# A change to a kernel

A Trainium2 kernel in raw Bass. Each change is traced through the code before it is run; then its result is given, and at the end why.

## The inputs

From the reference program:

~~~python
D_MODEL = 2048
BATCH = 1
SEQ = 512
DEPTH = 1
DEC_BATCH = 8
DEC_SEQ = 8
PAST_LEN = 2048
PAGE_SIZE = 128
A_WINDOWS = (128, 512, 2048)
A_DILATIONS = (1, 4, 16)
A_GROUPS = 3
A_HEADS = 8
A_HEAD_DIM = 128
A_WIDTH = A_HEADS * A_HEAD_DIM
A_QBLOCK = 128
ATT_SCALE = A_HEAD_DIM ** -0.5
SSM_D_INNER = D_MODEL
SSM_HEAD_DIM = 64
SSM_HEADS = SSM_D_INNER // SSM_HEAD_DIM
SSM_GROUPS = 8
SSM_D_STATE = 128
SSM_CONV_W = 4
SSM_CHUNK = 128
SSM_CONV_DIM = SSM_D_INNER + 2 * SSM_GROUPS * SSM_D_STATE
QKV_WIDTH = A_GROUPS * A_WIDTH
IN_SPLITS = (QKV_WIDTH, QKV_WIDTH, QKV_WIDTH, A_WIDTH, SSM_D_INNER, SSM_CONV_DIM, SSM_HEADS, D_MODEL, D_MODEL)
IN_WIDTH = sum(IN_SPLITS)
NORM_EPS = 1e-6
kernel_name = "hybrid_dilated_attn_ssd_step"
_drawn_inputs = setup_inputs
def setup_inputs(seed: int = 0) -> dict:
    key = jax.random.key(seed)
    ks = jax.random.split(key, 24)
    f32 = jnp.float32
    def nrm(k, shape, s):
        return jax.random.normal(k, shape, f32) * s
    wb = [min(w, PAST_LEN) for w in A_WINDOWS]
    kv_shape = lambda n: (DEPTH, DEC_BATCH, n, 2, A_HEADS, A_HEAD_DIM)
    dt0 = jnp.exp(jax.random.uniform(ks[15], (DEPTH, SSM_HEADS), f32, np.log(1e-3), np.log(1e-1)))
    return {
        "x_prompt": nrm(ks[0], (BATCH, SEQ, D_MODEL), 1.0),
        "x_sample": nrm(ks[1], (DEC_BATCH, DEC_SEQ, D_MODEL), 1.0),
        "cache_a_w128": nrm(ks[2], kv_shape(wb[0]), 1.0),
        "cache_a_w512": nrm(ks[3], kv_shape(wb[1]), 1.0),
        "cache_a_w2048": nrm(ks[4], kv_shape(wb[2]), 1.0),
        "state_conv": nrm(ks[5], (DEPTH, DEC_BATCH, SSM_CONV_W - 1, SSM_CONV_DIM), 1.0),
        "state_ssm": nrm(ks[6], (DEPTH, DEC_BATCH, SSM_HEADS, SSM_HEAD_DIM, SSM_D_STATE), 0.1),
        "c_prompt": nrm(ks[7], (BATCH, D_MODEL), 1.0),
        "c_sample": nrm(ks[8], (DEC_BATCH, D_MODEL), 1.0),
        "w_ada": nrm(ks[9], (DEPTH, D_MODEL, 3 * D_MODEL), 0.2 * D_MODEL ** -0.5),
        "b_ada": nrm(ks[10], (DEPTH, 3 * D_MODEL), 0.01),
        "g_pre": 1.0 + nrm(ks[11], (DEPTH, D_MODEL), 0.05),
        "g_post": 1.0 + nrm(ks[12], (DEPTH, D_MODEL), 0.05),
        "w_in": nrm(ks[13], (DEPTH, D_MODEL, IN_WIDTH), D_MODEL ** -0.5),
        "conv_w": nrm(ks[14], (DEPTH, SSM_CONV_W, SSM_CONV_DIM), SSM_CONV_W ** -0.5),
        "conv_b": nrm(ks[16], (DEPTH, SSM_CONV_DIM), 0.01),
        "dt_bias": dt0 + jnp.log(-jnp.expm1(-dt0)),
        "a_log": jnp.log(jax.random.uniform(ks[17], (DEPTH, SSM_HEADS), f32, 1.0, 16.0)),
        "d_skip": 1.0 + nrm(ks[18], (DEPTH, SSM_HEADS), 0.05),
        "g_ssm": 1.0 + nrm(ks[19], (DEPTH, SSM_D_INNER), 0.05),
        "w_o_a": nrm(ks[20], (DEPTH, A_WIDTH, D_MODEL), A_WIDTH ** -0.5),
        "w_o_b": nrm(ks[21], (DEPTH, SSM_D_INNER, D_MODEL), SSM_D_INNER ** -0.5),
        "w_o": nrm(ks[22], (DEPTH, D_MODEL, D_MODEL), D_MODEL ** -0.5),
    }
def setup_inputs(seed=0):
    import zlib
    import numpy as np
    out = dict(_drawn_inputs(seed))
    spreads = {}
    factors = {'g_post': 8.0, 'conv_b': 3.402, 'd_skip': 8.0, 'g_ssm': 8.0, 'w_o_a': 4.46}
    for name, (base, spread) in spreads.items():
        noise = np.random.default_rng([zlib.crc32(name.encode()), seed]).standard_normal(out[name].shape)
        drawn = base * np.exp(spread * noise) if base else spread * noise
        out[name] = __import__('jax').numpy.asarray(drawn.astype(out[name].dtype))
    for name, factor in factors.items():
        out[name] = (out[name] * factor).astype(out[name].dtype)
    return out
~~~

## The kernel

This version passes the check below. Parts that the changes do not touch are left out, as marked.

~~~python
from contextlib import ExitStack
import concourse.bass as bass
from concourse import mybir
F32 = mybir.dt.float32
F32R = mybir.dt.float32r
ACT = mybir.ActivationFunctionType
ALU = mybir.AluOpType
AX = mybir.AxisListType.X
ds = bass.ds
P = 128
D = 2048
KT = D // P
SEQ = 512
NB = 8
NT = 8
SAMP = NB * NT
TOK = SEQ + SAMP
NSEQ = 1 + NB
GROUPS = ((128, 1), (512, 4), (2048, 16))
H = 8
E = 128
AW = H * E
# ... lines 23 to 33 left out
HALF = TOK // 2
# ... lines 35 to 37 left out
MASK0 = SEQ + 3
SETS = [(2, c, (c,)) for c in range(8)] + [(1, c, (c, c + 4)) for c in range(4)] + [(0, 0, tuple(range(8)))]
NSETS = len(SETS)
def shape_constants():
# ... lines 42 to 63 left out
    seg[:, 0:SEQ:P] = 0
    seg[:, SEQ:TOK:NT] = 0
# ... lines 66 to 71 left out
    def sb(self, name, shape, dt=F32):
        return self.ctx.enter_context(self.nc.sbuf_tensor(name, shape, dt))
    def ps(self, name, shape=(P, 512)):
        return self.ctx.enter_context(self.nc.psum_tensor(name, list(shape), F32))
    def sem(self, name):
        if not self.sems:
            self.ctx.callback(self.nc.all_engine_barrier)
            self.ctx.callback(lambda: self.nc.clear_and_free_semaphores(self.sems))
        self.sems.append(self.nc.alloc_semaphore(name=name))
        return self.sems[-1]
    def prime(self, sems):
        engines = (self.nc.sync, self.nc.gpsimd, self.nc.scalar, self.nc.tensor, self.nc.vector)
        for i, sem in enumerate(sems):
            engines[i % len(engines)].sem_inc(sem, 1)
        self.nc.all_engine_barrier()
HEADS0 = 3 * H
UNITS = ([("q", g, h) for g in range(3) for h in range(H)]
         + [(kind, g, h) for h in range(H) for kind, g in
            (("k", 0), ("k", 1), ("k", 2), ("v", 0), ("v", 1), ("v", 2), ("z", 0))]
         + [("p", 0, n) for n in range(16, 64)] + [("t", 0, 0)] + [("r", 0, n) for n in range(32)])
NU1 = len(UNITS)
# ... lines 93 to 95 left out
for _u in range(NU1):
# ... lines 97 to 100 left out
def unit_cols(u):
    kind, g, n = UNITS[u]
    if kind in "qkv":
        return "qkv".index(kind) * QKV + g * AW + n * E, P
    if kind == "z":
        return COL_ZA + n * E, P
    if kind == "p":
        return COL_ZB + (n - 16) * P, P
    if kind == "t":
        return COL_DT, SH
    return COL_R + n * P, P
TO_PROJ = [kind != "v" for kind, _, _ in UNITS]
STORES = [[sum(1 for v in range(u + 1) if v % 2 == c and TO_PROJ[v]) for u in range(NU1)] for c in range(2)]
# ... lines 114 to 116 left out
LAST_DMAS = [{"q": 1, "k": 2, "v": 2}.get(kind, 0) for kind, _, _ in UNITS]
HEAD_OUT = [16 * sum(HEAD_DMAS[:u + 1]) for u in range(NU1)]
LAST_OUT = [16 * sum(LAST_DMAS[:u + 1]) for u in range(NU1)]
DCHUNKS = [(s, c) for s in range(NSETS) for c in range(4)]
GRAINS = [(i, t) for i, (s, c) in enumerate(DCHUNKS) for t in SETS[s][2]]
FIRST = [min(n for n, (i, _) in enumerate(GRAINS) if i == j) for j in range(len(DCHUNKS))]
NGR = len(GRAINS)
NCH = len(DCHUNKS)
ATT0, ATT_HEAD = 65, 20
KEYS0 = 54
NEWK0 = KEYS0 + NGR + 6
SOFT0 = NEWK0 + 6
VALS0 = SOFT0 + 6
NEWV0 = VALS0 + NGR + 1
FOLD0 = NEWV0 + 2
# ... lines 132 to 138 stand in the diff
        ev = m.sb("ev", [P, 2, TOK])
        cT = m.sb("cT", [P, KT, NSEQ])
        fold = m.sb("fold", [P, SAMP])
        small = m.sb("small", [P, 40])
        side = m.sb("side", [P, 18404])
        acc = [m.ps(f"acc{i}", (P, 2, 512)) for i in range(2)]
        ps_t, ps_w, ps_s = m.ps("ps_t"), m.ps("ps_w"), m.ps("ps_s", (P, 1024))
        ssq, root, rstd, eps = small[:, 0:5], small[:, 5:10], small[:, 10:15], small[:, 15:16]
        b1 = small[:, 16:32]
        stat = small[:, 32:36]
        x = side[:, 0:5 * D].rearrange("p (t d) -> p t d", t=5)
# ... lines 150 to 155 left out
        hF = ev
# ... lines 157 to 170 left out
        za = side[:, 16480:16992]
        mprompt = side[:, 16992:16992 + MASK0 + 2 * P]
        tokst = side[:, 17764:18404].rearrange("p (t e) -> p t e", t=5)
        zs = side[:, 10208:10720]
        oS = side[:, 10720:11232]
        c_in, v_in, x_in = m.sem("c_in"), m.sem("v_in"), m.sem("x_in")
        w_in = [m.sem(f"w_in{i}") for i in range(3)]
        c_act, c_t, c_ts, v_t, v_ts = (m.sem(n) for n in ("c_act", "c_t", "c_ts", "v_t", "v_ts"))
        ada_used, eps_set, sq_done, root_done, rstd_done, x_scaled = (
            m.sem(n) for n in ("ada_used", "eps_set", "sq_done", "root_done", "rstd_done", "x_scaled"))
# ... lines 181 to 186 stand in the diff
        mask_in, maskd_in, fold_set = m.sem("mask_in"), m.sem("maskd_in"), m.sem("fold_set")
        q_in, kd_in = [m.sem(f"q_in{i}") for i in range(2)], [m.sem(f"kd_in{i}") for i in range(2)]
        kd_mul, kd_sum, kn_mul, kn_sum = (m.sem(n) for n in ("kd_mul", "kd_sum", "kn_mul", "kn_sum"))
        sm_m, sm_x, sm_e, sm_w, sm_r, sm_p = (m.sem(n) for n in ("sm_m", "sm_x", "sm_e", "sm_w", "sm_r", "sm_p"))
        vd_in, vn_in = [m.sem(f"vd_in{i}") for i in range(2)], m.sem("vn_in")
        vd_mul, vd_sum, vn_mul, vn_sum, o_add = (m.sem(n) for n in ("vd_mul", "vd_sum", "vn_mul", "vn_sum", "o_add"))
        fold_t, zs_in, zs_s, os_g, os_out = (m.sem(n) for n in ("fold_t", "zs_in", "zs_s", "os_g", "os_out"))
        qk_in, va_in, za_in, za_s, oa_out = (m.sem(n) for n in ("qk_in", "va_in", "za_in", "za_s", "oa_out"))
        at_sc, at_m, at_x, at_e, at_i, at_pt, at_pc, at_o, at_on, at_ot, at_g = (
            m.sem(n) for n in ("at_sc", "at_m", "at_x", "at_e", "at_i", "at_pt", "at_pc", "at_o", "at_on", "at_ot", "at_g"))
# ... lines 197 to 201 left out
        STEPS = 4 * H * 5
# ... lines 203 to 209 left out
        def _(sp):
            sp.dma_start(crow[0:1, :], A["c_prompt"]).then_inc(c_in, 16)
            sp.dma_start(crow[1:NSEQ, :], A["c_sample"]).then_inc(c_in, 16)
            sp.dma_start(per["ident"][:, :], A["ident"]).then_inc(c_in, 16)
# ... lines 214 to 233 left out
            def weights(u):
# ... lines 235 to 238 left out
                else:
                    n = unit_cols(u)[0]
# ... lines 241 to 264 left out
            def decode_loads(half):
                if half == KEYS0 - 3:
                    sp.wait_ge(smp_out, LAST_OUT[HEADS0 - 1])
                    sp.wait_ge(gate_out, 16)
                    sp.dma_start(maskd, A["mask_dec"].rearrange("p (t g r) -> p t g r", t=NT, g=3)).then_inc(maskd_in, 16)
                    query_rows(2, 0)
                    query_rows(1, 1)
                for j in range(NCH):
                    if half == KEYS0 + FIRST[j] - 1:
                        key_chunk(j)
                        if j == 33:
# ... lines 276 to 282 stand in the diff
                    sp.wait_ge(kn_mul, 16)
                    query_rows(2, 0)
                if half == SOFT0 + 1:
                    sp.wait_ge(sm_e, NT)
                    for a in range(2):
                        sp.dma_start(dst8[64 * a:64 * a + 64, 3:5, :], dst8[64 - 64 * a:128 - 64 * a, 1:3, :]).then_inc(sm_w, 16)
                for j in range(NCH):
                    if half == VALS0 + FIRST[j] - 1:
                        if j == 0:
                            sp.wait_ge(kn_mul, 24)
# ... lines 293 to 296 left out
                if half == FOLD0 - 2:
                    sp.dma_start(zs.rearrange("p (h t) -> p h t", h=H),
                                 S["projT"][COL_ZA:COL_ZA + AW, SEQ:TOK].rearrange("(h e) t -> e h t", h=H)).then_inc(zs_in, 16)
                if half == FOLD0 + 2:
                    sp.wait_ge(os_g, 1)
                    sp.dma_start(S["oaT"][:, SEQ:TOK].rearrange("(h e) t -> e h t", h=H),
                                 oS.rearrange("p (h t) -> p h t", h=H)).then_inc(os_out, 16)
            def attention_loads(half):
                j = half - ATT0
                for h in range(H):
                    if j == 20 * h - 3:
                        last = HEADS0 + 7 * h + 2
                        sp.wait_ge(stored[0], 16 * STORES[0][last])
                        sp.wait_ge(stored[1], 16 * STORES[1][last])
                        if h:
                            sp.wait_ge(at_sc, 4 * h)
                        sp.dma_start(qk, S["projT"][0:2 * QKV, 0:SEQ].rearrange("(x h e) t -> h e x t", x=6, h=H)[h]).then_inc(qk_in, 16)
                    if j == 20 * h:
                        sp.wait_ge(tok_out, HEAD_OUT[HEADS0 + 7 * h + 5])
# ... lines 316 to 321 left out
                    if j == 20 * h + 4:
                        last = HEADS0 + 7 * h + 6
                        sp.wait_ge(stored[last % 2], 16 * STORES[last % 2][last])
                        if h:
                            sp.wait_ge(oa_out, 16 * h)
                        sp.dma_start(za, S["projT"][COL_ZA + h * E:COL_ZA + (h + 1) * E, 0:SEQ]).then_inc(za_in, 16)
            for u in range(NU1 + 4):
                if u < NU1:
# ... lines 330 to 345 left out
        def _(pool):
# ... lines 347 to 354 left out
            for u in range(NU1):
                cols = unit_cols(u)[1]
                s = SLOT_OF["u", u]
                pool.wait_ge(hi, u + 1)
                nc.gpsimd.tensor_tensor(wl[:, u % 2, :, 0:cols], raw[:, s % 3, :, 0:cols],
                                        wh[:, u % 2, :, 0:cols].bitcast(F32), ALU.subtract).then_inc(lo, 1)
                for _ in range(2 if u < HEADS0 else 1 if 44 <= u < 84 or u >= 101 else 0):
# ... lines 362 to 367 left out
        def _(act):
# ... lines 369 to 372 left out
            nc.scalar.activation(cact, crow, ACT.Silu).then_inc(c_act, 1)
            act.wait_ge(x_in, 80)
            act.wait_ge(c_t, 1)
            for t in range(5):
                n = P if t < 4 else SAMP
                if t:
                    act.wait_ge(sq_done, t)
                nc.scalar.activation(sq[0:n, :], x[0:n, t, :], ACT.Square, accum_out=ssq[0:n, t:t + 1]).then_inc(sq_done, 1)
            act.wait_ge(sq_done, 5)
            act.wait_ge(eps_set, 1)
            nc.scalar.activation(root[:, 0:4], ssq[:, 0:4], ACT.Sqrt, bias=eps, scale=1.0 / D).then_inc(root_done, 1)
# ... lines 384 to 390 stand in the diff
                if u >= 2:
                    act.wait_ge(used, u - 1)
                nc.scalar.activation(wh[:, u % 2, :, 0:cols], raw[:, s % 3, :, 0:cols], ACT.Copy).then_inc(hi, 1)
            def store_rows(u):
                kind, gi, h = UNITS[u]
                n = HEAD_ROWS.index(u)
                act.wait_ge(tok_t, n + 1)
                if n:
                    act.wait_ge(tok_out, HEAD_OUT[u - 1])
                nc.scalar.activation(tokst[:, 0:4, :], ps_t[:, :].rearrange("p (t e) -> p t e", e=E), ACT.Copy).then_inc(tok_c, 1)
# ... lines 401 to 403 left out
                if kind == "v":
                    cols = slice(gi * AW + h * E, gi * AW + (h + 1) * E)
                    act.dma_start(S["kvtok"][:, cols].rearrange("(t p) e -> p t e", p=P), tokst[:, 0:4, :]).then_inc(tok_out, 16)
            def store_samples(u):
# ... lines 408 to 410 left out
                if n:
                    act.wait_ge(smp_out, LAST_OUT[u - 1])
                nc.scalar.activation(tokst[0:SAMP, 4, :], ps_t[0:SAMP, 0:E], ACT.Copy).then_inc(smp_c, 1)
                act.wait_ge(smp_c, n + 1)
                act.dma_start(S["rows"][w].rearrange("(b h) g t e -> h g b t e", h=H)[h, gi], tokst[0:SAMP, 4, :]).then_inc(smp_out, 16)
                if kind != "q":
                    win = GROUPS[gi][0]
                    act.dma_start(newbuf[gi][:, win - NT:win, w - 1, h, :], tokst[0:SAMP, 4, :]).then_inc(smp_out, 16)
            def store_unit(u):
                c, (col, cols) = u % 2, unit_cols(u)
# ... lines 421 to 430 stand in the diff
                if at := step_of(half):
                    h, r, step = at
                    n = 4 * h + r
                    if step == 0:
                        if r == 1:
                            act.wait_ge(za_in, 16 * h + 16)
                            nc.scalar.activation(za, za, ACT.Silu).then_inc(za_s, 1)
                        act.wait_ge(at_x, n + 1)
                        nc.scalar.activation(prow, prow, ACT.Exp, bias=stat[:, 1:2], scale=SCALE, accum_out=stat[:, 2:3]).then_inc(at_e, 1)
                    if step == 2:
# ... lines 441 to 443 left out
                        nc.scalar.activation(pT, ps_s[:, 0:768].rearrange("p (x q) -> p x q", x=6), ACT.Copy).then_inc(at_pc, 1)
                j = half - ATT0 - 3
                if j >= 20 and j % 20 == 0 and j <= 20 * H:
                    h = j // 20 - 1
                    act.wait_ge(at_g, 4 * h + 4)
                    act.dma_start(S["oaT"][h * E:(h + 1) * E, 0:SEQ], za).then_inc(oa_out, 16)
# ... lines 450 to 464 left out
            for u in range(NU1):
                if u + 1 < NU1:
# ... lines 467 to 476 left out
            for c in range(2):
                act.wait_ge(stored[c], 16 * STORES[c][NU1 - 1])
            act.wait_ge(tok_out, HEAD_OUT[NU1 - 1])
            act.wait_ge(smp_out, LAST_OUT[NU1 - 1])
            act.wait_ge(oa_out, 16 * H)
        @block.tensor
        def _(pe):
            ident = per["ident"]
            ps_h = [a[:, :, :].rearrange("p a n -> p (a n)") for a in acc]
# ... lines 486 to 516 left out
                s = SLOT_OF["g", n]
                pe.wait_ge(w_in[s % 3], 16 * (s // 3 + 1))
                if n >= 2:
                    pe.wait_ge(gate_d, n - 1)
                for k in range(KT):
                    mm = nc.tensor.matmul(ps_s[0:NSEQ, (n % 2) * 512:(n % 2) * 512 + P], cT[:, k, :], raw[:, s % 3, k, :],
                                          start=(k == 0), stop=(k == KT - 1))
                mm.then_inc(ada_used, 1)
            def multiply(u, half):
                c, cols = u % 2, unit_cols(u)[1]
                if half == 0:
# ... lines 528 to 539 stand in the diff
                n = HEAD_ROWS.index(u)
                pe.wait_ge(evac, u + 1)
                pe.wait_ge(smp_c, sum(1 for v in LAST_ROWS if v < u))
                for t in range(4):
# ... lines 544 to 550 stand in the diff
                    pe.wait_ge(tok_c, HEAD_ROWS.index(u) + 1)
                nc.tensor.transpose(ps_t[0:SAMP, 0:P], ev[:, u % 2, SEQ:TOK], ident[:, :]).then_inc(smp_t, 1)
            def attention(half):
                if back := back_of(half):
                    n = 4 * back[0] + back[1]
                    pe.wait_ge(at_on, n + 1)
                    nc.tensor.transpose(ps_w[:, 2 * P:3 * P], oN, ident[:, :]).then_inc(at_ot, 1)
                if at := step_of(half):
                    h, r, step = at
                    n = 4 * h + r
                    if step == 0:
# ... lines 562 to 565 left out
                        nc.tensor.matmul(ps_s[:, 0:512], qk[:, 0, r:SEQ:4], qk[:, 3, :], start=True, stop=True)
                        nc.tensor.matmul(ps_s[:, 512:640], qk[:, 1, r:SEQ:4], qk[:, 4, r:SEQ:4], start=True, stop=True)
                        nc.tensor.matmul(ps_s[:, 640:768], qk[:, 2, r:SEQ:4], qk[:, 5, r:SEQ:4], start=True,
# ... lines 569 to 575 left out
                        pe.wait_ge(at_pc, n + 1)
                        if n:
                            pe.wait_ge(at_g, n)
                        if r == 0:
                            pe.wait_ge(va_in, 48 * h + 48)
                        for y in range(6):
                            vt = y if y < 4 else (4 + r if y == 4 else 8 + r)
                            mm = nc.tensor.matmul(ps_w[:, P:2 * P], pT[:, y, :], vP[:, vt, :], start=(y == 0), stop=(y == 5))
                        mm.then_inc(at_o, 1)
            def fold_halves():
                pe.wait_ge(o_add, 4)
# ... lines 587 to 593 stand in the diff
                    token_rows(u - 1)
                attention(2 * u)
                multiply(u, 1)
                if u and u - 1 in LAST_ROWS:
                    sample_rows(u - 1)
                attention(2 * u + 1)
                if 1 <= u <= NGATE:
                    gate(u - 1)
                if u == FOLD0 // 2:
                    pe.wait_ge(smp_c, len(LAST_ROWS))
                    fold_halves()
        @block.vector
        def _(dve):
            TT, TS, TR = nc.vector.tensor_tensor, nc.vector.tensor_scalar, nc.vector.tensor_reduce
            vec = per["vec"]
            dve.wait_ge(c_t, 1)
            nc.vector.tensor_copy(cT[:, :, :], ps_t[:, 0:KT * NSEQ].rearrange("p (k s) -> p k s", s=NSEQ)).then_inc(c_ts, 1)
            TT(fold[:, :], per["ident"][:, 0:SAMP], per["ident"][:, SAMP:P], ALU.add).then_inc(fold_set, 1)
            dve.wait_ge(v_t, 1)
            nc.vector.tensor_copy(vec[:, 0:112], ps_w[:, 0:112]).then_inc(v_ts, 1)
            nc.vector.tensor_copy(vec[:, 112:240], ps_w[:, 128:256]).then_inc(v_ts, 1)
            dve.wait_ge(v_ts, 2)
            TS(b1, vec[:, KT:2 * KT], 1.0, None, ALU.add).then_inc(v_ts, 1)
            dve.wait_ge(v_ts, 3)
            def modulate(n):
                k = n // 2
                dve.wait_ge(ada_used, n + 1)
                src = ps_s[:, (n % 2) * 512:(n % 2) * 512 + NSEQ]
                if n % 2 == 0:
                    TS(mod[:, k, 0:NSEQ], src, vec[:, k:k + 1], None, ALU.add).then_inc(mod_done, 1)
                else:
# ... lines 625 to 631 stand in the diff
                hs = hF[:, k % 2, SEQ:TOK].rearrange("p (b t) -> p b t", t=NT)
                bank = acc[k % 2][:, :, :].rearrange("p a n -> p (a n)")
                psm = bank[:, SEQ:TOK].rearrange("p (b t) -> p b t", t=NT)
                TT(hs, psm, mod[:, k, NSEQ + 1:2 * NSEQ].unsqueeze(2).broadcast_to((P, NB, NT)), ALU.mult).then_inc(h_m, 1)
                TS(hF[:, k % 2, 0:SEQ], bank[:, 0:SEQ], mod[:, k, NSEQ:NSEQ + 1], mod[:, k, 0:1], ALU.mult, ALU.add)
                dve.wait_ge(h_m, k + 1)
                TT(hs, hs, mod[:, k, 1:NSEQ].unsqueeze(2).broadcast_to((P, NB, NT)), ALU.add).then_inc(h_f, 1)
                low(k)
            for k in range(KT):
                modulate(2 * k)
                modulate(2 * k + 1)
# ... lines 643 to 652 left out
            def gate(n):
# ... lines 654 to 656 left out
                TT(grow[:, n * P:(n + 1) * P], ps_s[0:NSEQ, (n % 2) * 512:(n % 2) * 512 + P], bgate[:, n * P:(n + 1) * P],
                   ALU.add).then_inc(gate_d, 1)
            def key_grain(n):
                j, t = GRAINS[n]
                (s, c), first = DCHUNKS[j], FIRST[j] == n
                gi = SETS[s][0]
                if first:
# ... lines 664 to 667 left out
                if j == 48 and first:
# ... lines 669 to 674 left out
                TR(sc[:, t, gi, 16 * c:16 * c + 16], prod.rearrange("p (r e) -> p r e", e=E), AX, ALU.add).then_inc(kd_sum, 1)
            def key_news(gi, n0):
                for t in range(NT):
# ... lines 678 to 685 left out
                    TR(sc[:, t, gi, 64:68], prod[:, 0:512].rearrange("p (r e) -> p r e", e=E), AX, ALU.add).then_inc(kn_sum, 1)
            def value_grain(n):
                j, t = GRAINS[n]
                (s, c), first = DCHUNKS[j], FIRST[j] == n
                gi = SETS[s][0]
                if first:
# ... lines 692 to 699 left out
                TR(og[:, 0 if gi == 2 else 1, t, 32 * c:32 * c + 32], prod.rearrange("p (e r) -> p e r", r=64), AX,
                   ALU.add).then_inc(vd_sum, 1)
            def merge(n):
                if n > 1:
                    dve.wait_ge(o_add, n - 1)
                TT(og[:, 0, :, :], og[:, 0, :, :], og[:, 1, :, :], ALU.add).then_inc(o_add, 1)
                dve.wait_ge(o_add, n)
            def value_news():
# ... lines 708 to 710 left out
                for t in range(NT):
# ... lines 712 to 717 left out
                    TR(og[:, 1, t, :], prod[:, 0:1536].rearrange("p (e n) -> p e n", n=12), AX, ALU.add).then_inc(vn_sum, 1)
# ... lines 719 to 722 left out
            def softmax(half):
                if half == SOFT0 - 1:
                    dve.wait_ge(kn_sum, 24)
                    dve.wait_ge(maskd_in, 16)
                    TT(sc[:, :, :, 0:8], sc[:, :, :, 0:8], maskd[:, :, :, 0:8], ALU.add).then_inc(sm_m, 1)
                    TT(sc[:, :, :, 64:68], sc[:, :, :, 64:68], maskd[:, :, :, 8:12], ALU.add).then_inc(sm_m, 1)
# ... lines 729 to 732 left out
                if half == SOFT0 + 2:
# ... lines 734 to 736 left out
                    TT(dst8[:, 6, :], dst8[:, 1, :], dst8[:, 5, :], ALU.subtract).then_inc(sm_m, 1)
                    TT(dst8[:, 7, :], dst8[:, 3, :], dst8[:, 5, :], ALU.subtract).then_inc(sm_m, 1)
# ... lines 739 to 744 left out
                    TT(dst8[:, 8, :], dst8[:, 8, :], dst8[:, 9, :], ALU.add).then_inc(sm_m, 1)
# ... lines 746 to 754 left out
            def attention(half):
                if at := step_of(half):
                    h, r, step = at
                    n = 4 * h + r
                    if step == 0:
# ... lines 760 to 764 left out
                        TT(prow[:, 0:SEQ], ps_s[:, 0:SEQ], mprompt[:, 3 - r:3 - r + SEQ], ALU.add).then_inc(at_m, 1)
                        TT(prow[:, SEQ:768], ps_s[:, SEQ:768], mprompt[:, MASK0:MASK0 + 2 * P], ALU.add).then_inc(at_m, 1)
# ... lines 767 to 775 left out
                        dve.wait_ge(at_o, n + 1)
                        TS(oN, ps_w[:, P:2 * P], stat[:, 3:4], None, ALU.mult).then_inc(at_on, 1)
                if back := back_of(half):
                    h, r = back
                    dve.wait_ge(at_ot, 4 * h + r + 1)
                    if r == 0:
                        dve.wait_ge(za_s, h + 1)
                    TT(za[:, r:SEQ:4], ps_w[:, 2 * P:3 * P], za[:, r:SEQ:4], ALU.mult).then_inc(at_g, 1)
            def gated():
                dve.wait_ge(fold_t, 1)
                dve.wait_ge(zs_s, 1)
# ... lines 787 to 793 stand in the diff
                    key_grain(half - KEYS0)
                if half == NEWK0:
                    dve.wait_ge(kd_in[0], 16 * (NCH // 2) + 32)
                    key_news(0, 0)
                    key_news(1, 8)
                if half == NEWK0 + 3:
                    dve.wait_ge(q_in[0], 96)
                    key_news(2, 16)
                softmax(half)
                if 0 <= half - VALS0 < NGR:
                    value_grain(half - VALS0)
                if half == NEWV0:
                    value_news()
# ... lines 807 to 812 stand in the diff
        self.nc, self.kt = nc, kt
        self.raw = m.sb(f"w_raw{tag}", [P, slots, kt, BC])
        self.wh = m.sb(f"w_hi{tag}", [P, 2, kt, P], F32R)
        self.wl = m.sb(f"w_lo{tag}", [P, 2, kt, P], F32R)
        self.ev = m.sb(f"ev{tag}", [P, 2, TOK])
        self.acc = [m.ps(f"acc{tag}{i}", (P, 2, 512)) for i in range(2)]
        self.w_in = [m.sem(f"w_in{tag}{i}") for i in range(3)]
        self.hi = m.sem(f"hi_done{tag}")
        self.lo = m.sem(f"lo_done{tag}")
        self.used = m.sem(f"mm_done{tag}")
        self.evac = m.sem(f"evac_done{tag}")
# ... lines 824 to 827 left out
    def high(self, act, slot, uses, c, u, cols=P):
# ... lines 829 to 831 left out
        self.nc.scalar.activation(self.wh[:, c, :, 0:cols], self.raw[:, slot, :, c * P:c * P + cols],
                                  ACT.Copy).then_inc(self.hi, 1)
    def low(self, pool, slot, c, u, cols=P):
        pool.wait_ge(self.hi, u + 1)
        self.nc.gpsimd.tensor_tensor(self.wl[:, c, :, 0:cols], self.raw[:, slot, :, c * P:c * P + cols],
                                     self.wh[:, c, :, 0:cols].bitcast(F32), ALU.subtract).then_inc(self.lo, 1)
    def multiply(self, pe, c, u, aH, aL, half, cols=P):
        if half == 0:
            pe.wait_ge(self.lo, u + 7)
            pe.wait_ge(self.evac, u + 1)
        out = self.acc[c][0:cols, half, 0:HALF]
        sl = slice(half * HALF, (half + 1) * HALF)
        kt = self.kt
        for k in range(kt):
            self.nc.tensor.matmul(out, self.wh[:, c, k, 0:cols], aH[:, k, sl], start=(k == 0), stop=False)
            self.nc.tensor.matmul(out, self.wh[:, c, k, 0:cols], aL[:, k, sl], start=False, stop=False)
            mm = self.nc.tensor.matmul(out, self.wl[:, c, k, 0:cols], aH[:, k, sl], start=False, stop=(k == kt - 1))
        if half == 1:
            mm.then_inc(self.used, 1)
    def copy_out(self, act, c, u, half_u, cols=P):
        act.wait_ge(self.stored[c], half_u * 16 + 1)
        act.wait_ge(self.used, u + 3)
        self.nc.scalar.activation(self.ev[0:cols, c, :].rearrange("p (a n) -> p a n", a=2),
                                  self.acc[c][0:cols, :, 0:HALF], ACT.Copy).then_inc(self.evac, 1)
        act.wait_ge(self.evac, u + 3)
CHUNKS = [(c, c * P, P) for c in range(4)] + [(4, SEQ, SAMP)]
TILES = ((0, 2, 0, 2 * P), (2, 1, D, P), (3, 1, D + SG * P, P))
KA = AW // P
CSL = slice(NT - 1, SAMP, NT)
def phase_ssm(nc, A, S, per):
    with ExitStack() as ctx:
        m = Mem(nc, ctx)
        ext = m.sb("ext", [P, 4, SEQ + 3])
# ... lines 865 to 949 left out
        def _(sp):
# ... lines 951 to 955 left out
            def conv_rows(G):
                wait(sp, "cv", G, 0)
                for q, n, ch, step in TILES:
                    rows = S["projT"][ds(at(G, step, COL_XBC + ch), n * P), :].rearrange("(q p) t -> p q t", p=P)
                    sp.dma_start(ext[:, q:q + n, 3:3 + SEQ], rows[:, :, 0:SEQ]).then_inc(sems["ext_in"], 16)
                    sp.dma_start(exs[:, q:q + n, :], rows[:, :, SEQ:TOK]).then_inc(sems["exs_in"], 16)
            def pa_block(G):
                sp.wait_ge(pa.lo, at(G, 2, 6))
                sp.dma_start(pa.raw[:, 0, :, :], wa[:, :, ds(at(G, BC), BC)]).then_inc(pa.w_in[0], 16)
                for c in range(2):
                    sp.wait_ge(pa.evac, at(G, 2, c + 1))
# ... lines 967 to 981 left out
            def group(G, N):
# ... lines 983 to 986 left out
                for q, n, ch, step in TILES:
                    for dst, rows in ((A["p_conv"][0].rearrange("b k c -> (b k) c"), slice(0, 3)),
                                      (A["s_conv"][0].rearrange("b k c -> (b k) c"), slice(3, 27))):
# ... lines 990 to 1035 left out
        def _(pool):
# ... lines 1037 to 1041 left out
            cw = per["vec"][:, 112:240].rearrange("p (k c) -> p k c", k=CW)
            cb, gs = per["vec"][:, 80:112], per["vec"][:, 64:80]
# ... lines 1044 to 1055 left out
            def group(G, N):
# ... lines 1057 to 1069 left out
                for hh in range(2):
                    for j in range(2):
                        part = slice(64 * hh, 64 * hh + 64)
# ... lines 1073 to 1087 left out
        def _(act):
# ... lines 1089 to 1094 left out
            for k in range(KA):
                act.wait_ge(o_in[k % 4], (k // 4) * 16 + 16)
                nc.scalar.activation(oH[:, k, :], oF[:, k % 4, :], ACT.Copy).then_inc(o_hi, 1)
# ... lines 1098 to 1102 left out
            def pa_high(G, c):
# ... lines 1104 to 1106 left out
                nc.scalar.activation(pa.wh[:, c, :, :], pa.raw[:, 0, :, c * P:(c + 1) * P], ACT.Copy).then_inc(pa.hi, 1)
                act.wait_ge(r_in[c], at(G, 16, 16))
                nc.scalar.activation(ra[:, c, :], ra[:, c, :], ACT.Sigmoid).then_inc(r_s, 1)
            def pa_store(G, c):
                act.wait_ge(pa.evac, at(G, 2, c + 3))
                act.dma_start(S["maT"][ds(at(G, BC, c * P), P), :], pa.ev[:, c, :]).then_inc(pa.stored[c], 16)
            def group(G, N):
                wait(act, "sel_t", G, 1)
                wait(act, "conv_out", G, 0)
                nc.scalar.activation(selr[:, :], X[1][0:27, :], ACT.Copy).then_inc(sems["sel_c"], 1)
                wait(act, "stt", G, 0)
                wait(act, "bm", G, 0)
                for t, _, n in CHUNKS:
                    wait(act, "tt", G, t + 1)
                    wait(act, "xd", G, t + 1)
                    nc.scalar.activation(Bt[0:n, t, :], X[t % 2][0:n, 2 * P:3 * P], ACT.Copy).then_inc(sems["bt"], 1)
                wait(act, "csr_in", G, 16)
                wait(act, "sn_m", G, 0)
                nc.scalar.activation(ElS[:, :, :], csr[:, :, SEQ + NT - 1:TOK:NT], ACT.Exp).then_inc(sems["els"], 1)
                wait(act, "yo_d", G, 0)
                for c, t0, n in CHUNKS:
# ... lines 1128 to 1145 left out
                    if c < 4:
                        wait(act, "h0_t", G, c + 1)
                        wait(act, "ys_t", G, max(c - 1, 0))
                        nc.scalar.activation(h0T[:, c % 2, :], pa.acc[0][:, c % 2, :], ACT.Copy).then_inc(sems["h0_c"], 1)
                wait(act, "ps_t", G, 1)
                wait(act, "p_out", G, 0)
                nc.scalar.activation(Sout[:, :, :], Y[:, 0:2 * P].rearrange("p (j n) -> p j n", j=2), ACT.Copy).then_inc(sems["ps_c"], 1)
# ... lines 1153 to 1159 left out
                for half, bank in enumerate((Y, Z)):
                    nc.scalar.activation(rst[:, half * HALF:(half + 1) * HALF], bank[:, 0:HALF], ACT.Sqrt,
# ... lines 1162 to 1164 left out
                for j in range(2):
                    nc.scalar.activation(yT[:, j, :], yT[:, j, :], ACT.Copy, scale=gvl[:, j:j + 1]).then_inc(sems["yn"], 1)
# ... lines 1167 to 1172 left out
        def _(pe):
            ident = per["ident"]
# ... lines 1175 to 1191 left out
            def carried(G, k):
                wait(pe, "h0_c", G, k + 1)
                if k == 0:
                    pe.wait_ge(pa.evac, at(G, 2, 2))
                j = k // 2
                for i in range(4):
                    b = 4 * (k % 2) + i
                    mm = nc.tensor.matmul(pa.acc[1][:, 0, j * SAMP + b * NT:j * SAMP + (b + 1) * NT], h0T[:, k % 2, i * P:(i + 1) * P],
                                          xa[:, 3, SEQ + b * NT:SEQ + (b + 1) * NT], start=True, stop=True)
                mm.then_inc(sems["ys_t"], 1)
            def states_back(G, k):
                if k == 0:
                    wait(pe, "h0_in", G, 32)
                    pe.wait_ge(pa.evac, at(G, 2, 1))
                if k >= 2:
                    wait(pe, "h0_c", G, k - 1)
                for i in range(4):
                    mm = nc.tensor.transpose(pa.acc[0][:, k % 2, i * P:(i + 1) * P], h0[:, k // 2, 4 * (k % 2) + i, :], ident[:, :])
# ... lines 1210 to 1223 left out
            def group(G, N):
# ... lines 1225 to 1282 left out
                for half, bank in enumerate((Y, Z)):
                    for j in range(2):
                        mm = nc.tensor.matmul(bank[:, 0:HALF], ones[:, :], ysq[:, j, half * HALF:(half + 1) * HALF],
# ... lines 1286 to 1297 left out
        def _(dve):
            TT, TS, STT = nc.vector.tensor_tensor, nc.vector.tensor_scalar, nc.vector.scalar_tensor_tensor
            dve.wait_ge(pre_in, 16 * 4)
            TS(dr[:, :], dr[:, :], hv[:, 0:1], None, ALU.add).then_inc(pre_d, 1)
# ... lines 1302 to 1304 left out
            STT(dtv[:, :], dr[:, :], 0.0, dn[:, :], ALU.max, ALU.add).then_inc(pre_d, 1)
# ... lines 1306 to 1308 left out
            nc.vector.tensor_tensor_scan(csv[:, :], seg[:, :], dn[:, :], 0.0, ALU.mult, ALU.add).then_inc(pre_d, 1)
# ... lines 1310 to 1317 left out
            dve.sem_inc(pa.evac, 2)
            for k in range(KA):
                dve.wait_ge(o_hi, k + 1)
                TT(oL[:, k, :], oF[:, k % 4, :], oH[:, k, :].bitcast(F32), ALU.subtract).then_inc(o_lo, 1)
            dve.wait_ge(pre_d, 11)
            def columns(G):
# ... lines 1324 to 1333 left out
                TC(sel[:, :, 0:3], ext[:, :, SEQ:SEQ + 3]).then_inc(sems["sel_d"], 1)
# ... lines 1335 to 1337 left out
            def conv(G, kk):
# ... lines 1339 to 1341 left out
                for q in range(4):
                    w = cwl[:, kk, q:q + 1]
                    for out, src in ((xc[:, q, 0:SEQ], ext[:, q, kk:kk + SEQ]),
                                     (xc[:, q, SEQ:TOK].rearrange("p (b t) -> p b t", t=NT), extS[:, q, :, kk:kk + NT])):
                        if kk == 0:
                            TS(out, src, w, cwl[:, CW, q:q + 1], ALU.mult, ALU.add).then_inc(sems["cv"], 1)
                        else:
                            STT(out, src, w, out, ALU.mult, ALU.add).then_inc(sems["cv"], 1)
            def gate_a(G, c):
# ... lines 1351 to 1353 left out
                TT(pa.ev[:, c, :].rearrange("p (a n) -> p a n", a=2), pa.acc[c][:, :, 0:HALF],
                   ra[:, c, :].rearrange("p (a n) -> p a n", a=2), ALU.mult).then_inc(pa.evac, 1)
            def decays(G, c):
# ... lines 1357 to 1359 left out
                for h in range(4):
                    TS(dec[0:n, h, 0:n], csr[0:n, h, t0:t0 + n], csg[0:n, c, h:h + 1], 0.0, ALU.subtract, ALU.min).then_inc(sems["dd"], 1)
                wait(dve, "xe", G, max(c - 1, 0))
                if c < 4:
                    TT(de4[:, :], csr[:, :, t0 + n - 1], csg[:, c, :], ALU.subtract).then_inc(sems["d4"], 1)
                else:
                    wait(dve, "lm", G, 0)
                    TT(lastm[:, :, :], csr[0:SAMP, :, SEQ + NT - 1:TOK:NT], owner[:, :].unsqueeze(1).broadcast_to((SAMP, 4, NB)),
                       ALU.mult).then_inc(sems["lm"], 1)
                    wait(dve, "lm", G, 1)
                    nc.vector.tensor_reduce(de4[0:SAMP, :], lastm[:, :, :], AX, ALU.add).then_inc(sems["lm"], 1)
                    wait(dve, "lm", G, 2)
                    TT(de4[0:SAMP, :], de4[0:SAMP, :], csg[0:SAMP, 4, :], ALU.subtract).then_inc(sems["d4"], 1)
            def group(G, N):
# ... lines 1374 to 1384 left out
                for c, t0, n in CHUNKS:
                    cols = slice(t0, t0 + n)
# ... lines 1387 to 1397 left out
                    if c < 4:
                        TT(Cs[:, :, :], El[:, :, :], xa[:, 3, cols].unsqueeze(1).broadcast_to((P, 4, P)), ALU.mult).then_inc(sems["cs"], 1)
# ... lines 1400 to 1410 left out
                    for j in range(2):
                        STT(yT[:, j, cols], xa[:, j, cols], dkl[:, j:j + 1], Y[:, j * P:j * P + n], ALU.mult, ALU.add).then_inc(sems["yd"], 1)
                    if c < 4:
# ... lines 1414 to 1420 left out
                        TT(St[:, :], St[:, :], Z[:, 0:256], ALU.add).then_inc(sems["sd"], 1)
                wait(dve, "ys_t", G, 4)
                wait(dve, "ya", G, 0)
                for j in range(2):
                    for hh in range(2):
                        part = slice(64 * hh, 64 * hh + 64)
                        TT(yo[part, j, :], pa.acc[1][part, 0, j * SAMP:(j + 1) * SAMP], El2[part, 0, 2 * j + hh, 0:SAMP], ALU.mult).then_inc(sems["yo_d"], 1)
                wait(dve, "yo_d", G, 4)
                wait(dve, "yd", G, 10)
                TT(yT[:, :, SEQ:TOK], yT[:, :, SEQ:TOK], yo[:, :, :], ALU.add).then_inc(sems["ya"], 1)
# ... lines 1431 to 1438 left out
                for k in range(4):
                    wait(dve, "sn_t", G, k + 1)
                    hv4 = h0[:, k // 2, 4 * (k % 2):4 * (k % 2) + 4, :].rearrange("p b n -> p (b n)")
                    TT(hv4, hv4, X[k % 2][:, :], ALU.add).then_inc(sems["sn_a"], 1)
# ... lines 1443 to 1449 left out
def phase_out(nc, A, S, per):
    NU = D // P
    NBO = D // BC
    with ExitStack() as ctx:
# ... lines 1454 to 1481 left out
        def _(sp):
# ... lines 1483 to 1485 left out
            for n in range(1, 2 * NBO):
                src = wb if n < NBO else wo
                g.load(sp, n, n % 3, src[:, :, (n % NBO) * BC:(n % NBO + 1) * BC])
                for u in (2 * n - 2, 2 * n - 1):
                    if u < NU:
# ... lines 1491 to 1494 left out
                        sp.dma_start(g.ev[:, u % 2, :], S["maT"][u * P:(u + 1) * P, :]).then_inc(ma_in[u % 2], 16)
# ... lines 1496 to 1519 left out
        def _(act):
# ... lines 1521 to 1532 left out
            for k in range(KT):
                act.wait_ge(y_in, 16 * KT)
                nc.scalar.activation(aH[:, k, :], mF[:, k, :], ACT.Copy).then_inc(a_hi, 1)
# ... lines 1536 to 1540 left out
            for k in range(KT):
                act.wait_ge(mrg, k + 1)
                nc.scalar.activation(aH[:, k, :], mF[:, k, :], ACT.Copy).then_inc(a_hi, 1)
            for v in range(NU):
# ... lines 1545 to 1550 left out
                nc.scalar.activation(g.ev[:, u % 2, :].rearrange("p (a n) -> p a n", a=2),
                                     g.acc[u % 2][:, :, 0:HALF], ACT.Copy).then_inc(g.evac, 1)
# ... lines 1553 to 1559 left out
        def _(pe):
            ident = per["ident"]
            pe.sem_inc(g.used, 2)
            pe.wait_ge(a_lo, KT)
            def back(v):
                pe.wait_ge(g.evac, NU + v + 3)
                if v >= 2:
                    pe.wait_ge(o_c, 2 * (v - 1))
                for t in range(5):
                    n = P if t < 4 else SAMP
                    mm = nc.tensor.transpose(pT[v % 2][0:n, t * P:(t + 1) * P], g.ev[:, v % 2, t * P:t * P + n], ident[:, :])
# ... lines 1571 to 1580 left out
        def _(dve):
            TT = nc.vector.tensor_tensor
            def low(k):
                TT(aL[:, k % KT, :], mF[:, k % KT, :], aH[:, k % KT, :].bitcast(F32), ALU.subtract).then_inc(a_lo, 1)
            dve.sem_inc(g.evac, 2)
# ... lines 1586 to 1590 left out
            for u in range(NU):
# ... lines 1592 to 1594 left out
                TT(mF[:, u, :].rearrange("p (a n) -> p a n", a=2), g.acc[u % 2][:, :, 0:HALF],
                   rb[:, u % 2, :].rearrange("p (a n) -> p a n", a=2), ALU.mult).then_inc(g.evac, 1)
                dve.wait_ge(g.evac, u + 3)
                TT(mF[:, u, :], mF[:, u, :], g.ev[:, u % 2, :], ALU.add).then_inc(mrg, 1)
# ... lines 1599 to 1602 left out
            for v in range(NU):
                dve.wait_ge(o_t, v + 1)
                cols = slice(v * P, (v + 1) * P)
                nc.vector.tensor_copy(out[:, 0:4, cols], pT[v % 2][:, 0:512].rearrange("p (t c) -> p t c", t=4)).then_inc(o_c, 1)
                nc.vector.tensor_copy(out[0:SAMP, 4, cols], pT[v % 2][0:SAMP, 512:640]).then_inc(o_c, 1)
# ... lines 1608 to 1611 left out
            nc.vector.tensor_reduce(stat[:, :, 0], ssq[:, :, :], AX, ALU.add).then_inc(st_d, 1)
# ... lines 1613 to 1616 left out
            for t in range(5):
# ... lines 1618 to 1624 left out
                TT(out[0:n, t, :], out[0:n, t, :], xT[t][0:n, :], ALU.add).then_inc(y_d, 1)
# ... lines 1626 to 1628 left out
OUTS = (("y_prompt", (1, SEQ, D)), ("y_sample", (NB, NT, D)),
        ("p_kv128", (1, 1, 128, 2, H, E)), ("p_kv512", (1, 1, 512, 2, H, E)), ("p_kv2048", (1, 1, 512, 2, H, E)),
        ("p_conv", (1, 1, CW - 1, CONV)), ("p_ssm", (1, 1, SH, 64, 128)),
        ("s_kv128", (1, NB, 128, 2, H, E)), ("s_kv512", (1, NB, 512, 2, H, E)), ("s_kv2048", (1, NB, 2048, 2, H, E)),
        ("s_conv", (1, NB, CW - 1, CONV)), ("s_ssm", (1, NB, SH, 64, 128)))
def build(nc, A, phases=9):
    S = {"gate": nc.dram_tensor("gate", (NSEQ, D), F32).ap(),
         "projT": nc.dram_tensor("projT", (INW, TOK), F32).ap(),
         "csT": nc.dram_tensor("csT", (SH, TOK), F32).ap(),
         "ynT": nc.dram_tensor("ynT", (D, TOK), F32).ap(),
         "maT": nc.dram_tensor("maT", (D, TOK), F32).ap(),
         "oaT": nc.dram_tensor("oaT", (AW, TOK), F32).ap(),
         "kvtok": nc.dram_tensor("kvtok", (SEQ, QKV), F32).ap(),
         "rows": nc.dram_tensor("rows", (3, NB * H, 3, NT, E), F32).ap()}
    with ExitStack() as keep:
        k = Mem(nc, keep)
# ... lines 1645 to 1652 stand in the diff
        if phases > 3:
            phase_out(nc, A, S, per)
def layouts(inputs):
    import numpy as np
    def tiles(w):
        k, n = w.shape
        return np.ascontiguousarray(w.reshape(k // P, P, n // P, P).transpose(2, 1, 0, 3)).reshape(n // P, P, (k // P) * P)
    w = inputs["w_in"][0]
    out = {"w_ada_t": tiles(inputs["w_ada"][0]),
           "w_in_t": tiles(np.concatenate([w[:, :COL_DT], w[:, COL_R:]], axis=1)),
           "w_dt_t": np.ascontiguousarray(w[:, COL_DT:COL_R].reshape(KT, P, SH).transpose(1, 0, 2)).reshape(P, KT * SH)}
# ... lines 1664 to 1666 left out
    for s, (gi, cls, _) in enumerate(SETS):
        d = GROUPS[gi][1]
        rows = caches[gi][:, cls:cls + (P - 1) * d + 1:d]
        keys[s] = rows[:, :, 0].reshape(NB, 2, 4, 16, H, E).transpose(2, 1, 0, 4, 3, 5).reshape(4, P, 16 * E)
        vals[s] = rows[:, :, 1].reshape(NB, 2, 64, H, 4, 32).transpose(4, 1, 0, 3, 5, 2).reshape(4, P, 32 * 64)
# ... lines 1672 to 1692 left out
~~~

## The check

Each version is built for the chip and then run in the instruction-level simulator with its race detector on. The run must end, and the outputs must be finite and agree with the reference within bounds. A version can fail by a data race, a semaphore race, a deadlock, NaN or inf, wrong values, a read of memory that it has not written, or a refusal by the build. The simulator fills memory that was never written with NaN and refuses most reads of bytes that still belong to an earlier tile. The race detector takes semaphore waits and drains, with what follows from them, as order. Queue order serves between TensorE's matmuls and transposes, except in the row-tile case below; on another engine it does not order a compute instruction's write after an earlier compute instruction's read, whatever the distance. It also counts as data races, when nothing orders them, two engines on one PSUM bank and 32-partition quadrant, reads included; two matmuls from different row tiles of one tiling mode into one bank and quadrant; and two Pool instructions in which different Q7 cores both read or both write the same 16 partitions, the cores being counted from each operand's start partition. A wait on an engine's compute instruction covers its earlier compute instructions. Most reads of SBUF or PSUM bytes last written under another tensor's name are refused, padding included.

## Change 1, to the kernel above

~~~diff
--- before.py
+++ after.py
@@ -132,7 +132,8 @@
 def phase_front(nc, A, S, per):
     with ExitStack() as ctx:
         m = Mem(nc, ctx)
-        hH, hL = per["hH"], per["hL"]
+        hX = per["hX"]
+        hH, pair, hL = hX[:, :, 0:SEQ], hX[:, :, SEQ:SEQ + 2 * SAMP], hX[:, :, SEQ + 2 * SAMP:2 * TOK]
         raw = m.sb("w_raw", [P, 3, KT, P])
         wh = m.sb("w_hi", [P, 2, KT, P], F32R)
         wl = m.sb("w_lo", [P, 2, KT, P], F32R)
@@ -181,6 +182,7 @@
         mod_done, h_t, h_m, h_f, h_hi, h_lo = (m.sem(n) for n in ("mod_done", "h_t", "h_m", "h_f", "h_hi", "h_lo"))
         bg_in, gate_d, gate_out = m.sem("bg_in"), m.sem("gate_d"), m.sem("gate_out")
         hi, lo, used, evac = m.sem("hi_done"), m.sem("lo_done"), m.sem("mm_done"), m.sem("evac_done")
+        smp_e, smp_a = m.sem("smp_evac"), m.sem("smp_added")
         stored = [m.sem(f"stored{i}") for i in range(2)]
         tok_t, tok_c, tok_out = m.sem("tok_t"), m.sem("tok_c"), m.sem("tok_out")
         smp_t, smp_c, smp_out = m.sem("smp_t"), m.sem("smp_c"), m.sem("smp_out")
@@ -276,7 +278,7 @@
                             sp.wait_ge(kd_mul, FIRST[32])
                             query_rows(0, 0)
                 if half == NEWK0 - 1:
-                    sp.wait_ge(smp_out, LAST_OUT[HEADS0 + 7 * H - 2])
+                    sp.wait_ge(smp_out, LAST_OUT[HEADS0 + 7 * H - 5])
                     sp.wait_ge(kd_mul, NGR)
                     new_rows(1, 0, kd_in[0])
                 if half == NEWK0 + 2:
@@ -384,7 +386,7 @@
             nc.scalar.activation(root[0:SAMP, 4:5], ssq[0:SAMP, 4:5], ACT.Sqrt, bias=eps[0:SAMP, :], scale=1.0 / D).then_inc(root_done, 1)
             for k in range(KT):
                 act.wait_ge(h_f, k + 1)
-                nc.scalar.activation(hH[:, k, :], hF[:, k % 2, :], ACT.Copy).then_inc(h_hi, 1)
+                nc.scalar.activation(hX[:, k, 0:TOK], hF[:, k % 2, :], ACT.Copy).then_inc(h_hi, 1)
             def high(u):
                 s, cols = SLOT_OF["u", u], unit_cols(u)[1]
                 act.wait_ge(w_in[s % 3], 16 * (s // 3 + 1))
@@ -421,10 +423,11 @@
                 if u >= 2:
                     act.wait_ge(stored[c], 16 * STORES[c][u - 2])
                 act.wait_ge(used, u + 1)
-                nc.scalar.activation(ev[0:cols, c, :].rearrange("p (a n) -> p a n", a=2),
-                                     acc[c][0:cols, :, 0:HALF], ACT.Copy).then_inc(evac, 1)
+                nc.scalar.activation(ev[0:cols, c, 0:SEQ], acc[c][0:cols, 0, :], ACT.Copy).then_inc(evac, 1)
+                nc.scalar.activation(ev[0:cols, c, SEQ:TOK], acc[c][0:cols, 1, 0:SAMP], ACT.Copy).then_inc(smp_e, 1)
                 if TO_PROJ[u]:
                     act.wait_ge(evac, u + 1)
+                    act.wait_ge(smp_a, u + 1)
                     n = SEQ if UNITS[u][0] in "qk" else TOK
                     act.dma_start(S["projT"][col:col + cols, 0:n], ev[0:cols, c, 0:n]).then_inc(stored[c], 16)
             def attention(half):
@@ -528,12 +531,15 @@
                     pe.wait_ge(lo, u + 1)
                     if u >= 2:
                         pe.wait_ge(evac, u - 1)
-                out = acc[c][0:cols, half, 0:HALF]
-                sl = slice(half * HALF, (half + 1) * HALF)
-                for k in range(KT):
-                    nc.tensor.matmul(out, wh[:, c, k, 0:cols], hH[:, k, sl], start=(k == 0), stop=False)
-                    nc.tensor.matmul(out, wh[:, c, k, 0:cols], hL[:, k, sl], start=False, stop=False)
-                    mm = nc.tensor.matmul(out, wl[:, c, k, 0:cols], hH[:, k, sl], start=False, stop=(k == KT - 1))
+                        pe.wait_ge(smp_a, u - 1)
+                out, outs = acc[c][0:cols, 0, :], acc[c][0:cols, 1, 0:2 * SAMP]
+                for k in range(half * KT // 2, (half + 1) * KT // 2):
+                    first, last = k == 0, k == KT - 1
+                    nc.tensor.matmul(out, wh[:, c, k, 0:cols], hH[:, k, :], start=first, stop=False)
+                    nc.tensor.matmul(outs, wh[:, c, k, 0:cols], pair[:, k, :], start=first, stop=False)
+                    nc.tensor.matmul(out, wh[:, c, k, 0:cols], hL[:, k, :], start=False, stop=False)
+                    nc.tensor.matmul(outs[:, 0:SAMP], wl[:, c, k, 0:cols], pair[:, k, 0:SAMP], start=False, stop=last)
+                    mm = nc.tensor.matmul(out, wl[:, c, k, 0:cols], hH[:, k, :], start=False, stop=last)
                 if half == 1:
                     mm.then_inc(used, 1)
             def token_rows(u):
@@ -544,7 +550,7 @@
                     mm = nc.tensor.transpose(ps_t[:, t * P:(t + 1) * P], ev[:, u % 2, t * P:(t + 1) * P], ident[:, :])
                 mm.then_inc(tok_t, 1)
             def sample_rows(u):
-                pe.wait_ge(evac, u + 1)
+                pe.wait_ge(smp_a, u + 1)
                 if u:
                     pe.wait_ge(smp_c, sum(1 for v in LAST_ROWS if v < u))
                 if u in HEAD_ROWS:
@@ -587,7 +593,7 @@
                 for t in range(NT):
                     mm = nc.tensor.matmul(ps_t[:, t * SAMP:(t + 1) * SAMP], og[:, 0, t, :], fold[:, :], start=True, stop=True)
                 mm.then_inc(fold_t, 1)
-            pe.wait_ge(h_lo, KT)
+            pe.wait_ge(h_lo, 2 * KT)
             for u in range(NU1):
                 multiply(u, 0)
                 if u and u - 1 in HEAD_ROWS:
@@ -625,7 +631,8 @@
                     TS(mod[:, k, NSEQ:2 * NSEQ], src, b1[:, k:k + 1], vec[:, 48 + k:49 + k], ALU.add, ALU.mult).then_inc(mod_done, 1)
             def low(k):
                 dve.wait_ge(h_hi, k + 1)
-                TT(hL[:, k, :], hF[:, k % 2, :], hH[:, k, :].bitcast(F32), ALU.subtract).then_inc(h_lo, 1)
+                TT(hL[:, k, :], hF[:, k % 2, 0:SEQ], hH[:, k, :].bitcast(F32), ALU.subtract).then_inc(h_lo, 1)
+                TT(pair[:, k, SAMP:], hF[:, k % 2, SEQ:TOK], pair[:, k, 0:SAMP].bitcast(F32), ALU.subtract).then_inc(h_lo, 1)
             def normed(k):
                 dve.wait_ge(mod_done, 2 * k + 2)
                 dve.wait_ge(h_t, k + 1)
@@ -787,7 +794,13 @@
                 TT(oS.rearrange("p (h b t) -> p h b t", h=H, b=NB),
                    ps_t[:, :].rearrange("p (t b h) -> p h b t", t=NT, b=NB),
                    zs.rearrange("p (h b t) -> p h b t", h=H, b=NB), ALU.mult).then_inc(os_g, 1)
+            def add_samples(u):
+                c, cols = u % 2, unit_cols(u)[1]
+                dve.wait_ge(smp_e, u + 1)
+                TT(ev[0:cols, c, SEQ:TOK], ev[0:cols, c, SEQ:TOK], acc[c][0:cols, 1, SAMP:2 * SAMP], ALU.add).then_inc(smp_a, 1)
             for half in range(2 * NU1):
+                if half % 2 == 0 and half:
+                    add_samples(half // 2 - 1)
                 if half % 2 == 1 and 1 <= half // 2 <= NGATE:
                     gate(half // 2 - 1)
                 if 0 <= half - KEYS0 < NGR:
@@ -807,6 +820,7 @@
                 attention(half)
                 if half == FOLD0 + 1:
                     gated()
+            add_samples(NU1 - 1)
 NORM_ORDER = [[], [], [], [], [0, 1], [2, 3], [4, 5], [6, 7], [8], [9], [10], [11], [12], [13], [14], [15]]
 class Gemm:
     def __init__(self, nc, m, kt, tag, slots=3):
@@ -1645,8 +1659,7 @@
         per = {"ident": k.sb("ident_sb", [P, P]), "vec": k.sb("vec", [P, 240])}
         with ExitStack() as early:
             e = Mem(nc, early)
-            per["hH"] = e.sb("hH", [P, KT, TOK], F32R)
-            per["hL"] = e.sb("hL", [P, KT, TOK], F32R)
+            per["hX"] = e.sb("hX", [P, KT, 2 * TOK], F32R)
             phase_front(nc, A, S, per)
         if phases > 2:
             phase_ssm(nc, A, S, per)
~~~

### Trace

1. Hunks in order.
- `hX` [P, 16, 1152] F32R replaces `hH` and `hL`. Its views are `hH` = columns 0:512, `pair` = 512:640 and `hL` = 640:1152.
- New semaphores `smp_e` and `smp_a`.
- SP's wait at half `NEWK0 - 1` drops from `LAST_OUT[HEADS0 + 7 * H - 2]` to `- 5`.
- The ACT copy writes `hX[:, k, 0:TOK]`.
- `store_unit` evacuates bank 0 (`evac`) and bank 1 columns 0:64 (`smp_e`), and waits on `smp_a` before its DMA.
- `multiply` splits k by half, writing bank 0 (512 columns) and bank 1 (128 columns).
- `sample_rows` waits on `smp_a`. PE's wait before the unit loop becomes `h_lo` at 32.
- `low` writes `hL` and `pair[:, k, SAMP:]`.
- DVE gains `add_samples`, called at each even half and once after the loop.
- The allocation of `hH` and `hL` becomes `hX`.

2. Layout and space. `hX` takes 16·1152·4 = 73,728 bytes, and the two old tensors took 2·16·576·4 = 73,728, so there is no growth. ACT fills columns 0:576, which are `hH` and the high half of `pair`. DVE fills 640:1152 and 576:640. Together they cover every column under the one name before PE passes `h_lo` at 32. The last increment for k=15 is the 32nd.

3. Is `hF` overwritten while the second subtraction still reads it? `low(k)` reads `hF[:, k % 2]`. `normed(k+1)` runs `dve.wait_ge(h_m, k + 2)` on an instruction issued after `low(k)`, so that wait covers both reads before `normed(k+2)` writes the slot. Two increments per k would weaken any other waiter on `h_lo`. The one printed is doubled, and lines 486 to 516 and 643 to 652 are left out.

4. Matmul arithmetic. Half 0 runs k=0..7 and half 1 runs k=8..15. At k=0, `start` is set once in bank 0 and once in bank 1, and both clears happen before any accumulation there. Bank 1 columns 0:64 collect wh·H + wl·H, and columns 64:128 collect wh·L. All terms of the old product appear once. The output is 512 fp32 (one bank) or 128 fp32, both legal. For k=15, columns 64:128 get no `stop`. By the Trainium skill's PSUM page the last flag has no effect on hardware, so the data is complete. `used` sits on the final matmul, and matmuls complete in program order.

5. Evacuation, middle unit u=40, c=0. ACT waits for `used` at 41, reads bank 0, then reads bank 1 and gives `smp_e`=41. DVE at half 82 waits for 41, reads bank 1 columns 64:128 and adds into `ev[..., SEQ:TOK]`. ACT and DVE touch bank 1 one after the other. Only one operand is in PSUM, which VectorE allows. For unit "t", cols=32 is used on both sides.

6. Reuse. PE at u=42 waits for `evac` 41 and `smp_a` 41. The latter follows `smp_e` 41, so both readers of bank 1 are finished. ACT's overwrite of `ev` slot 0 for u=42 waits for `used` 43, which follows PE's `smp_a` wait and the unit-40 transposes issued at u=41. This holds for "v" units too, where ACT itself does not wait on `smp_a`. At u=0 and 1 there is no earlier reader in this loop. The earlier uses of `acc` and `ev` as `hF` close through `h_lo` at 32.

7. Consumers. `token_rows` reads only columns 0:512, which `evac` covers. `sample_rows(u-1)` waits for `smp_a` ≥ u. The projT DMA waits for both. "q" and "k" units send only 0:512.

8. Can PE and DVE cycle? `sample_rows(u-1)` at PE's u needs DVE at the start of half 2u. DVE's `gate(u-1)` at half 2u+1 needs PE's u to be complete, and that needs only `add_samples(u-1)`. That closes. The first trip is `sample_rows(0)`, met by DVE at half 2. The last is `add_samples(160)` after half 321, matching `smp_a` 161 in ACT's `store_unit(160)`.

9. ACT cycle. `store_unit(u)` now holds ACT until DVE reaches half 2u+2. If `attention(2u+1)` followed it on ACT, DVE at half 2u+1 might wait for an Exp behind that hold. Lines 467 to 476 give the order and are left out, so this point stays unproved.

10. SP cycle. NGR=96, so NEWK0=54+96+6=156. DVE at half 156 needs `new_rows(1, ...)`, which SP issues after its `smp_out` wait. The old index is 24+56-2=78, the last v unit. `add_samples(78)` runs at half 158, behind half 156, so the old wait would now deadlock. The new index is 75, head 7's k unit for group 2. `add_samples(75)` runs at half 152, and PE transposes it at u=76. That cycle is gone.

11. Is 75 enough for the data? `new_rows(1, ...)` presumably reads `rows[1]`, and unit 75 is the last k. `store_samples` waits for `LAST_OUT[u - 1]` before its next pair of DMAs, so unit 76 cannot supply the count early. The first key wait, at half 51, needs unit 23, added at half 48.

12. Values. Units 76 to 78 write `rows[2]`. The old wait also covered them, the new one does not. The new-value load comes near half 264 (NEWV0=265). Unit 77 is covered when ACT waits before storing unit 78, but the DMA of unit 78 signals only `smp_out`, whose one later printed waiter is ACT's end. By the DMA page, sharing a queue gives no completion order. Whether the value load waits for itself lies in lines 293 to 296 or in `new_rows`, both left out. A DRAM race is possible but not shown.

13. Attention loads. For head 0, SP at half 62 waits for unit 26's store, which needs half 54. For head 7 it waits at half 202 for unit 75, needing half 152. The `za` load at 69+20h needs unit 30+7h, added at 62+14h. Each is behind its consumer.

14. Weighing. No printed line shows a certain fault. The riskiest new access is DVE's read of bank 1 with its write to `ev`, closed by `dve.wait_ge(smp_e, u + 1)` and `pe.wait_ge(smp_a, u - 1)`. The leading doubt is the `rows[2]` read after the lowered wait, then ACT's order in step 9. The forecast is a pass with considerable reserve.

Verdict before the run: it passes the check (chance of passing: 57 in 100).

### Result

The version passed the check. It also gave the right result on a Trainium2 chip.

## Why change 1 passed

A near version deadlocked:

~~~text
DeadlockException: Deadlock detected!
simulate(): machine quiescent with 6 timeline(s) still parked — deadlock:
  Core 0: SP waits for ACT, ACT waits for DVE, DVE waits for SP.
  The program has branches, so an instruction said to be still to come may never run.
  Core 0: SP is stuck at I-492 (EventSemaphore, just before kernel.py:260): smp_out (Sem139) is 1888 and must be >= 1920. ACT I-2807 (DMACopy, kernel.py:417) would add 16, but comes 3 instructions after I-2802, where ACT is stuck; 1 more instruction would add to it.
[cut]
~~~

From that version to this one:

~~~diff
--- before.py
+++ after.py
@@ -279,5 +279,5 @@
                             query_rows(0, 0)
                 if half == NEWK0 - 1:
-                    sp.wait_ge(smp_out, LAST_OUT[HEADS0 + 7 * H - 2])
+                    sp.wait_ge(smp_out, LAST_OUT[HEADS0 + 7 * H - 5])
                     sp.wait_ge(kd_mul, NGR)
                     new_rows(1, 0, kd_in[0])
~~~

The easiest place to break was the wait cycle SP, ACT, DVE around half 156 (54 + 96 + 6). There DVE runs `add_samples(77)`, then waits on `kd_in[0]` for rows that SP loads in `new_rows(1, 0, kd_in[0])`. SP first waits on `smp_out`. In the near version it waits for `LAST_OUT[78]`, which is (24 + 8·12)·16 = 1920. Unit 78 is the last v unit. Its sample columns are summed by `add_samples(78)` at half 158, behind the blocked wait, and its transpose needs that sum through `pe.wait_ge(smp_a, u + 1)`.

The message shows `smp_out` at 1888, which is `LAST_OUT[77]`, and the cycle of the three engines. It does not name ACT's stuck wait; likely that is `smp_a` for unit 79 in `store_unit`.

`LAST_OUT[HEADS0 + 7 * H - 5]` is `LAST_OUT[75]` = 1824, the last k unit. Its sum comes at half 152, so SP can go on. The deciding rule comes from the code, and the message confirms it: a wait may not need work queued behind its own consumer.

Bank 1 is kept safe by `dve.wait_ge(smp_e, u + 1)` and `pe.wait_ge(smp_a, u - 1)`, in line with the PSUM page's rule for one bank and quadrant.

The trace in hindsight. The forecast was right. Step 10 decided it: it predicted the near version's deadlock and its repair, with 156, 158 and 152 all correct. Step 1 is false in "called at each even half": `if half % 2 == 0 and half` skips half 0, giving 160 calls plus the final one, 161. Step 13 is false in "Each is behind its consumer": the sums come ahead, 54 before 62 and 152 before 202.

Steps 3, 9 and 12 rested on left-out lines, and step 11's "presumably" was a guess. The pass shows that the ACT order of step 9 does not deadlock. For step 12's `rows[2]` race, this version has the lowered wait and the detector reported nothing.

To carry over. When a change moves part of a result onto an engine that also consumes later loads, compare the half at which each load's wait can be met with the half at which that engine blocks for the load. Check that the wait covers the rows that load needs, and none whose work is queued behind the point where that engine blocks.
